# Four-layer trunk: recurrent mixer, gated feed-forward, sparse attention, gated feed-forward

A Trainium2 kernel in Tile, and a series of changes to it. Each change is traced through the code, then its result is given.

`trunk` chains four generators, `rwkv`, `ffn`, `dsa` and `ffn`, and `drive` interleaves the start of each with the end of the one before it. `rwkv` works on four units, two sequence halves by two head groups. The string `CFG['order']` fixes the order in which their stages are traced: projections, low-rank terms, triangular inverse (`invert`) and the chunked state recurrence (`wkv`). Large products split float32 operands into a high and a low float32r part and sum three matmuls in PSUM, while ScalarE, VectorE and GpSimd split, evacuate and normalise. Tiles share slots by tag. A tile takes its slot at its first write, and the scheduler derives semaphores from the recorded reads and writes.

## The inputs

The reference program's inputs, by name, type and shape:

~~~text
x: float32 [1, 1024, 1024]
ln_g: float32 [2, 2, 1024]
ln_b: float32 [2, 2, 1024]
rwkv_mix: float32 [1, 6, 1024]
rwkv_w_rkv: float32 [1, 3, 1024, 1024]
rwkv_w0: float32 [1, 1024]
rwkv_w1: float32 [1, 1024, 64]
rwkv_w2: float32 [1, 64, 1024]
rwkv_a0: float32 [1, 1024]
rwkv_a1: float32 [1, 1024, 64]
rwkv_a2: float32 [1, 64, 1024]
rwkv_v0: float32 [0, 1024]
rwkv_v1: float32 [0, 1024, 32]
rwkv_v2: float32 [0, 32, 1024]
rwkv_g1: float32 [1, 1024, 160]
rwkv_g2: float32 [1, 160, 1024]
rwkv_k_k: float32 [1, 1024]
rwkv_k_a: float32 [1, 1024]
rwkv_r_k: float32 [1, 16, 64]
rwkv_lnx_g: float32 [1, 1024]
rwkv_lnx_b: float32 [1, 1024]
rwkv_w_o: float32 [1, 1024, 1024]
dsa_w_in: float32 [1, 1024, 456]
dsa_q_norm_g: float32 [1, 256]
dsa_kv_norm_g: float32 [1, 128]
dsa_w_uq: float32 [1, 256, 1024]
dsa_w_uk: float32 [1, 16, 64, 128]
dsa_w_uv: float32 [1, 16, 128, 64]
dsa_w_qidx: float32 [1, 256, 512]
dsa_kidx_g: float32 [1, 64]
dsa_kidx_b: float32 [1, 64]
dsa_w_o: float32 [1, 1024, 1024]
rel_bias: float32 [32, 16]
ffn_w_up: float32 [2, 1024, 5632]
ffn_conv_w: float32 [2, 3, 5632]
ffn_conv_b: float32 [2, 5632]
ffn_w_down: float32 [2, 2816, 1024]
~~~

## The kernel

This version passes the check below. Parts that the changes do not touch are left out, as marked.

~~~python
import math
from contextlib import ExitStack, nullcontext
import concourse.bass as bass
import concourse.tile as tile
from concourse import mybir
F32 = mybir.dt.float32
F32R = mybir.dt.float32r
BF16 = mybir.dt.bfloat16
AF = mybir.ActivationFunctionType
ALU = mybir.AluOpType
AX = mybir.AxisListType
D = 1024
T = 1024
KT = 8
E05 = math.exp(-0.5)
ALPHA = 4.0 ** 0.25
LN_EPS = 1e-5
GN_EPS = 64e-5
F_FF = 2816
NF = F_FF // 128
V_MIX, V_W0, V_A0, V_KK, V_KA, V_RK = 0, 48, 56, 64, 72, 80
V_CW, V_CB = 88, 88 + 2 * 3 * 44
V_END = V_CB + 2 * 44
B_LG, B_LB, B_LN = 0, 1, 2
class Ctx:
    pass
class Rows:
    def __init__(self, pool, name):
        self.tiles = [pool.tile([128, D], F32, name=f"{name}_{i}") for i in range(8)]
    def __getitem__(self, idx):
        r, c = idx if isinstance(idx, tuple) else (idx, slice(None))
        return self.tiles[r.start // 128][:, c]
def f32(ap):
    return ap.bitcast(F32)
def split(k, raw, hi, lo, hi_eng="a", lo_eng="p"):
    nc = k.nc
    if hi_eng == "a":
        nc.scalar.copy(hi, raw)
    elif hi_eng == "v":
        nc.vector.tensor_copy(hi, raw)
    else:
        nc.gpsimd.tensor_scalar(hi, raw, 1.0, 0.0, ALU.mult, ALU.add)
    eng = nc.vector if lo_eng == "v" else nc.gpsimd
    eng.tensor_tensor(lo, raw, f32(hi), ALU.subtract)
def mm3(k, ps, lhs, rhs, start, stop, **kw):
    mm = k.nc.tensor.matmul
    mm(ps, lhs[0], rhs[0], start=start, stop=False, **kw)
    mm(ps, lhs[0], rhs[1], start=False, stop=False, **kw)
    mm(ps, lhs[1], rhs[0], start=False, stop=stop, **kw)
def rstd_of(k, pool, var, n, eps, scale=1.0, tag="rs"):
    nc = k.nc
    ve = pool.tile([128, n], F32, name="ve", tag=tag + "v", bufs=2)
    nc.vector.tensor_scalar(ve, var, scale, eps, ALU.mult, ALU.add)
    rs = pool.tile([128, n], F32, name="rs", tag=tag + "r", bufs=2)
    nc.gpsimd.tensor_tensor(rs, ve, k.mhalf[:, :n], ALU.pow)
    return rs
def layer_norm_rows(k, pool, res, g, b, out, eng="pp", sums=None, junk=None):
    nc = k.nc
    def tiny(name, n=1):
        return pool.tile([128, n], F32, name=name, tag=name, bufs=2)
# ... lines 61 to 84 left out
def load_rows(k, pool, idx, tag, bufs):
    t = pool.tile([128, D], F32, name=f"row{idx}", tag=tag, bufs=bufs)
    k.nc.sync.dma_start(t, k.bvec[idx : idx + 1, :].to_broadcast([128, D]))
    return t
def wsplit(k, u, ap, n=512, lo_eng="v", raw=None):
    raw = (raw or u)("wr")[:, :n]
    lo, hi = u("wl", F32R)[:, :n], u("wh", F32R)[:, :n]
    k.nc.sync.dma_start(raw, ap)
    split(k, raw, hi, lo, "a", lo_eng)
    return hi, lo
def out_z(k, acc, Z, z, g):
    zt = [z(tt, g) for tt in range(4)]
    for i in range(4):
        pt = acc("zt")
        for tt in range(4):
            k.nc.tensor.transpose(pt[:, tt * 128 : (tt + 1) * 128], zt[tt][:, i * 128 : (i + 1) * 128], k.ident)
        split(k, pt, Z[:, 0, i], Z[:, 1, i], "a", "v")
    return Z
def residual(k, r, src, row, ch, ps):
    k.nc.sync.dma_start(r, src[row : row + 128, ch * 512 : (ch + 1) * 512])
    k.nc.vector.scalar_tensor_tensor(r, r, ALPHA, ps, ALU.mult, ALU.add)
def norm_store(k, pool, r, lnw, dst, row, eng="pp", **kw):
    layer_norm_rows(k, pool, r, *lnw, r, eng, **kw)
    for ch in range(2):
        k.nc.sync.dma_start(dst[row : row + 128, ch * 512 : (ch + 1) * 512], r[ch])
# ... lines 110 to 130 left out
    def w_of(kt, ch, u, lo_eng):
        return wsplit(k, u, w_ap[kt * 128 : (kt + 1) * 128, ch * 512 : (ch + 1) * 512], lo_eng=lo_eng, raw=raw)
    def part(tt, ch, kt, w):
        Zk = Z[kt // 4][:, :, kt % 4, tt * 128 : tt * 128 + 128]
        mm3(k, a[tt, ch], (Zk[:, 0], Zk[:, 1]), w, kt == 0, kt == KT - 1)
# ... lines 136 to 163 left out
def run(gen, n=1 << 30):
    for _ in range(n):
        if next(gen, gen) is gen:
            return
# ... lines 168 to 176 left out
def chain(*gens):
    for g in gens:
        yield from g
def once(f, *args):
    f(*args)
    yield
PHASE = 1024
SKEW = 576
class Even:
    def __init__(self, tc, name, first=False, **kw):
        self.parts, self.first, self.odd = [], first, {}
        for n in ("odd", ""):
            cm = tc.tile_pool(name=name + n, bufs=1, reuse_waits="tile", **kw)
            self.parts.append((cm, cm.__enter__()))
    def tile(self, shape, dtype, name, tag=None, bufs=1):
        n = mybir.dt.size(dtype)
        for x in shape[1:]:
            n *= x
        kw = dict(name=name, tag=tag, bufs=bufs) if tag else dict(name=name)
        if n % PHASE == 0 and tag not in self.odd:
            return self.parts[1][1].tile(shape, dtype, **kw)
        key = tag or name
        self.odd[key] = max(self.odd.get(key, 0), -(-n // 32) * 32 * bufs)
        return self.parts[0][1].tile(shape, dtype, **kw)
    def close(self):
        rest = (SKEW * self.first - sum(self.odd.values())) % PHASE
        if rest:
            self.parts[0][1].tile([128, rest // 4], F32, name="rest")
        for cm, _ in reversed(self.parts):
            cm.__exit__(None, None, None)
class Pools:
    def __init__(self, tc):
        self.tc, self.open = tc, {}
    def add(self, name, **kw):
        return Even(self.tc, name, **kw)
    def psum(self, name, **kw):
        cm = self.tc.tile_pool(name=name, bufs=1, reuse_waits="tile", space=bass.MemoryType.PSUM, **kw)
        pool = cm.__enter__()
        self.open[id(pool)] = cm
        return pool
    def close(self, *pools):
        for p in pools:
            if isinstance(p, Even):
                p.close()
            else:
                self.open.pop(id(p)).__exit__(None, None, None)
CFG = {'order': 'k0 r0 a0 A0 v0 l0 x0 d0 b0 i0 x1 l1 w0 W0 r1 d1', 'da': 'p', 'db': 'p', 'kk': 'p', 'uv': 'a', 'go': 'v', 'gz': 'p', 'wr': 'pppv', 'wk': 'vp', 'wv': 'pv', 'xl': 'ppp', 'xp': 'vppppppp', 'p1': 'q0 w q5 i4 t1 at i5', 'n1': 27, 'n2a': 26, 'n2b': 19, 'n3': 20, 'n4': 12, 'qp': 2, 'lag': 2, 'cm': 'pppp', 'phc': 'aaaa', 'olc': 'a', 'qm': 'av', 'quq': 'p', 'quk': 'v', 'sh': 16, 'tc': 'a', 'kve': 'a', 'cB': 'a', 'cU': 'a', 'cY': 'a', 'cV': 'aaaa', 'cR': 'aaaa', 'cT': 'a', 'cM': 'a', 'cUV': 'v', 'sq': 'a', 'kkE': 'a', 'pfl': 'n', 'l2': 'v', 'l1': 'v', 'wo0': 'vppvppvp', 'wl': 'ppvv', 'wl2': 'v', 'wl3': 'vv', 'gz2': 'v', 'yq': 'a', 'pfo': 0, 'pf0': 0, 'pf1': 1, 'pf2': 2, 'dwo0': 'pppppppp', 'dwl': 'vvvv', 'dwl2': 'v', 'dwl3': 'vv', 'tke': 'av', 'rt': 'f2 l0 z f0 f1 p0 p2 l1 f3 p1 p3 p4 l2 l4 l5 l3', 'dt': 'l0 a z l1 p0 p4 p2 p3 p1 l5 l2 l3 l4', 'eT1': 'pvpvvvpv', 'eT3': 'pvpvpppv', 'fs0': 'x0 x1 y1 y0 x2 y2 x3 y3 r0 r1 u0 r3 u3 r2 u4 u6 u2 u7 u5 u1', 'fs1': 'x0 y0 x1 x3 y1 x2 y2 r0 u0 y3 r1 r2 u1 r3 u3 u4 u2 u5 u6 u7', 'eT2': 'vvvvvvvv', 'e22': 'vvvvvvvv', 'eR': 'vvvvvvvv', 'tkp': 'vv', 'kvs': 1, 'ln0': 'pp', 'ln1': 'vv', 'ln2': 'pppppppv', 'ln3': 'pppppppv', 'ln4': ['pp', 'pp'], 'gl': 2, 'ga': '0g1g', 'dl0': 'pppppvppp'}
CP = lambda k, n: k.nc.vector.tensor_copy if n == "v" else k.nc.scalar.copy
def rwkv(k, src, dst):
    nc, tc = k.nc, k.tc
    E = lambda n: nc.vector if CFG[n] == "v" else nc.gpsimd
    pools = Pools(tc)
    P_, M_ = pools.add("rw", first=True, side="left"), pools.add("rwm", side="left")
    PS = pools.psum("rwps")
    DR = k.dram
    zs = Rows(DR, "zs")
    gsc = DR.tile([2, 160, 512], F32, name="gsc")
    def u(name, dt=F32):
        return P_.tile([128, 512], dt, name=name, tag="u", bufs=k.NU)
    def t(name, dt=F32):
        return M_.tile([128, 512], dt, name=name, tag="t", bufs=5)
    def w4(name, shape):
        return P_.tile(shape, F32, name=name, tag="w", bufs=1)
    def acc(name):
        return PS.tile([128, 512], F32, name=name, tag="acc", bufs=4)
    def mi(name):
        return PS.tile([128, 512], F32, name=name, tag="mi", bufs=1)
    def ud(name):
        return PS.tile([128, 512], F32, name=name, tag="ud", bufs=1)
    def stp(name):
        return PS.tile([128, 512], F32, name=name, tag="st", bufs=2)
    maskA = M_.tile([128, 128], F32, name="maskA")
    nc.sync.dma_start(maskA, k.c_maskA)
    selB = M_.tile([40, 4, 128], F32R, name="selB")
# ... lines 251 to 253 left out
    bsel = M_.tile([128, 2], F32, name="bsel")
    nc.sync.dma_start(bsel, k.c_bsel)
    smask = M_.tile([128, 512], F32, name="smask")
    nc.vector.memset(smask, 1.0)
    nc.vector.memset(smask.rearrange("p (c i) -> p c i", i=64)[:, :, 0:1], 0.0)
    omka = M_.tile([128, 8], F32, name="omka")
    nc.vector.tensor_scalar(omka, k.vec[:, V_KA : V_KA + 8], -1.0, 1.0, ALU.mult, ALU.add)
    omm = M_.tile([128, 48], F32, name="omm")
    nc.vector.tensor_scalar(omm, k.vec[:, V_MIX : V_MIX + 48], -1.0, 1.0, ALU.mult, ALU.add)
    SB = [M_.tile([128, 4, 2, 64], F32, name=f"S{g}") for g in range(2)]
    for z in SB:
        nc.gpsimd.memset(z, 0.0)
    wa2 = M_.tile([128, 1024], F32, name="wa2")
    nc.sync.dma_start(wa2[:64], k.w_w2[:64])
    nc.sync.dma_start(wa2[64:], k.w_a2[64:])
    halo = M_.tile([128, 8], F32, name="halo")
# ... lines 270 to 272 left out
    def load_x(hf):
        xT = P_.tile([128, 8, 513], F32, name="xT", tag="xT", bufs=1)
        nc.vector.tensor_copy(xT[:, :, 0:1], halo[:, :, None])
        for tt in range(4):
            for g in range(2):
                xr = u(f"xr{tt}")
                row = (hf * 4 + tt) * 128
                nc.sync.dma_start(xr, src[row : row + 128, g * 512 : (g + 1) * 512])
                pt = acc("pt")
                for i in range(4):
                    nc.tensor.transpose(pt[:, i * 128 : (i + 1) * 128], xr[:, i * 128 : (i + 1) * 128], k.ident)
                o = xT[:, 4 * g : 4 * g + 4, 1 + 128 * tt : 129 + 128 * tt]
                iv = pt.rearrange("p (a b) -> p a b", a=4)
                if g == 0:
                    nc.scalar.copy(o, iv)
                else:
                    nc.vector.tensor_copy(o, iv)
        if hf == 0:
            nc.vector.tensor_copy(halo[:, :, None], xT[:, :, 512:513])
        st[hf] = dict(xT=xT)
    def mixed(hf, kt, n, eng):
        xT = st[hf]["xT"]
        xm, lo, hi = t("xm"), u("xml", F32R), u("xmh", F32R)
        c = V_MIX + 8 * n + kt
        nc.scalar.activation(xm, xT[:, kt, 1:513], AF.Copy, scale=omm[:, c - V_MIX : c - V_MIX + 1])
        nc.vector.scalar_tensor_tensor(xm, xT[:, kt, 0:512], k.vec[:, c : c + 1], xm, ALU.mult, ALU.add)
        split(k, xm, hi, lo, "a", eng)
        return hi, lo
    def wtile(ap, n=512, lo_eng="v"):
        return wsplit(k, u, ap, n, lo_eng, raw)
    def raw(name):
        return P_.tile([128, 512], F32, name=name, tag="raw", bufs=3)
    def lora1(hf):
        xT = st[hf]["xT"]
        a = [acc("la") for _ in range(4)]
        for kt in range(KT):
            xx = t("xx")
            nc.vector.tensor_tensor(xx, xT[:, kt, 0:512], xT[:, kt, 1:513], ALU.subtract)
            w = raw("wl1")[:, :288]
            nc.sync.dma_start(w, k.w_l1[kt * 128 : (kt + 1) * 128, :])
            xm = {}
            for n in (3, 4, 5):
                xm[n] = u("xm")
                c = V_MIX + 8 * n + kt
                nc.vector.scalar_tensor_tensor(
                    xm[n], xx, k.vec[:, c : c + 1], xT[:, kt, 1:513], ALU.mult, ALU.add
                )
            for b, n, c0, c1, p0 in ((0, 3, 0, 64, 0), (1, 4, 64, 128, 64), (2, 5, 128, 256, 0), (3, 5, 256, 288, 96)):
                nc.tensor.matmul(
                    a[b][p0 : p0 + c1 - c0], w[:, c0:c1], xm[n], start=kt == 0, stop=kt == KT - 1
                )
        h = M_.tile([128, 512], F32, name="h", tag="h", bufs=1)
        nc.scalar.activation(h[:64], a[0][:64], AF.Tanh)
        nc.scalar.copy(h[64:], a[1][64:])
        tg = t("tg")
        nc.scalar.activation(tg, a[2], AF.Sigmoid)
        nc.sync.dma_start(gsc[hf, 0:128], tg)
        tg2 = t("tg2")
        nc.scalar.activation(tg2[96:], a[3][96:], AF.Sigmoid)
        nc.sync.dma_start(gsc[hf, 128:160], tg2[96:])
        st[hf].update(h=h)
    ahead = {}
    PF = [CFG['pf0'], CFG['pf1'], CFG['pf2']]
    kept = {}
    def pair(key, make, again):
# ... lines 338 to 343 left out
        if again:
            kept[key] = DR.tile([2, 128, 512], F32, name="kept_" + "_".join(map(str, key)))
# ... lines 346 to 349 left out
        def w():
            return wtile(
                k.w_rkv[n, kt * 128 : (kt + 1) * 128, g * 512 : (g + 1) * 512],
                lo_eng=(p_ := CFG[("wr", "wk", "wv")[n]])[kt % len(p_)],
            )
# ... lines 355 to 358 left out
    def prefetch(hf, n, g, m):
        for kt in range(m):
            ahead[hf, n, g, kt] = operands(hf, n, g, kt)
# ... lines 362 to 373 left out
    def vproj(hf, g):
        a = proj(hf, 2, g, True)
        if g == 0 and CFG["pfl"] == "n":
            prefetch(hf, 0, 1, PF[0])
        v = un[hf, g]["v"] = []
        for tt in range(4):
            v.append(M_.tile([128, 512], F32, name="v", tag="v", bufs=4))
            CP(k, CFG["cV"][tt])(v[tt], a[tt])
    def slot(ap, x):
        return ap.rearrange("p (c x i) -> p c x i", x=2, i=64)[:, :, x, :]
    def v2(ap):
        return ap.rearrange("p (c i) -> p c i", i=64)
    def lora2(hf, g):
        h_ = st[hf]
        AR = P_.tile([128, 4, 1024], F32, name="AR", tag="AR", bufs=2)
        BK = P_.tile([128, 4, 1024], F32, name="BK", tag="BK", bufs=1)
# ... lines 390 to 397 left out
    def decays(hf, g):
        s = un[hf, g]
        AR, BK = s["AR"], s["BK"]
        PC = M_.tile([128, 4, 8], F32, name="PC", tag="PC", bufs=2)
# ... lines 402 to 419 left out
    def head_sums(ps, src_, i):
        for tt in range(4):
            nc.tensor.matmul(
                ps[:, tt, 2 * i : 2 * i + 2], src_[:, tt * 128 : (tt + 1) * 128], bsel, start=True, stop=True
            )
    def kproj(hf, g):
        s = un[hf, g]
        AR, BK = s["AR"], s["BK"]
# ... lines 428 to 448 left out
        rn = M_.tile([128, 4, 8], F32, name="rn", tag="rn", bufs=1)
# ... lines 450 to 454 left out
        rnb = M_.tile([40, 512], F32R, name="rnb", tag="rnb", bufs=1)
# ... lines 456 to 462 left out
    def bonus(hf, g):
        s = un[hf, g]
        AR, BK = s["AR"], s["BK"]
        bon = M_.tile([128, 4, 8], F32, name="bon", tag="bon", bufs=2)
# ... lines 467 to 478 left out
    def rproj(hf, g):
        AR = un[hf, g]["AR"]
        a = proj(hf, 0, g, False)
        prefetch(hf, 1, g, PF[1])
        for i in range(4):
            CP(k, CFG["cR"][i])(slot(AR[:, i], 1), v2(a[i]))
    def prep(hf, g, half):
        s = un[hf, g]
        AR, BK = s["AR"], s["BK"]
        if half == 0:
            s["MA"], s["B"] = [], []
        for c in range(4 * half, 4 * half + 4):
            cs = slice(128 * c, 128 * c + 128)
            if c % 4 == 0:
                MA = M_.tile([128, 4, 8, 128], F32, name="MA", tag="MA", bufs=2)
# ... lines 494 to 504 left out
            B = M_.tile([128, 4, 128], F32, name="B", tag="B", bufs=8)
# ... lines 506 to 510 left out
    def invert(hf, g):
        s = un[hf, g]
        Ln = [m.rearrange("p c a i -> p (c a) i") for m in s["MA"]]
        Lt = P_.tile([128, 32, 32], F32, name="Lt", tag="Lt", bufs=1)
        for sub in range(2):
            for b in range(2):
                q = slice(64 * sub + 32 * b, 64 * sub + 32 * b + 32)
                nc.vector.transpose(
                    Lt[q], Ln[sub][64 + 32 * b : 96 + 32 * b, :, 32 * b : 32 * b + 32].rearrange("p n i -> p i n")
                )
        tmp = M_.tile([128, 256], F32, name="ltmp")
        for j in range(1, 31):
            n = 31 - j
            tv = tmp[:, : n * j].rearrange("p (n j) -> p n j", j=j)
            nc.vector.tensor_tensor(
                tv,
                Lt[:, j + 1 :, j : j + 1].to_broadcast([128, n, j]),
                Lt[:, j : j + 1, :j].to_broadcast([128, n, j]),
                ALU.mult,
            )
            nc.vector.tensor_tensor(Lt[:, j + 1 :, :j], Lt[:, j + 1 :, :j], tv, ALU.add)
        nc.vector.memset(Lt.rearrange("p a b -> p (a b)")[:, 0:1024:33], 1.0)
        for sub in range(2):
            L = Ln[sub]
            TX = w4("TX", [128, 32, 32])
            nc.vector.transpose(
                TX[64:96].rearrange("p n j -> p j n"), Lt[64 * sub : 64 * sub + 32].rearrange("p i j -> p j i")
            )
            for b in range(2):
                q = slice(64 + 32 * b, 96 + 32 * b)
                tr = nc.vector.transpose(
                    L[q, :, 32 * b : 32 * b + 32].rearrange("p n i -> p i n"),
                    Lt[64 * sub + 32 * b : 64 * sub + 32 * b + 32],
                )
            if sub == 0:
                inverted.append(tr)
            for o in (0, 16):
                ps = (mi if o else ud)("xps").rearrange("p (n i) -> p n i", i=32)
                for n in range(16):
                    nc.tensor.matmul(ps[96:, n], L[64:96, o + n, 32:64], TX[64:96, o + n], start=True, stop=True)
                CP(k, CFG["cT"])(TX[96:, o : o + 16], ps[96:])
            for o in (0, 16):
                ps = (mi if o else ud)("tps").rearrange("p (n i) -> p n i", i=32)
                for n in range(16):
                    nc.tensor.matmul(ps[64:96, n], TX[96:, o + n], L[96:, o + n, 32:64], start=True, stop=True)
                CP(k, CFG["cM"])(L[64:96, o : o + 16, 32:64], ps[64:96])
    def uv_fill(hf, g, c):
        s = un[hf, g]
        if c == 0:
            s["UV"] = []
            s["lgb"] = [M_.tile([128, 512], F32, name=n, tag=n, bufs=1) for n in ("lg", "lb")]
            for j, z in ((B_LG, 0), (B_LB, 1)):
                nc.sync.dma_start(
                    s["lgb"][z], k.bvec[j : j + 1, 512 * g : 512 * g + 512].to_broadcast([128, 512])
                )
        q, tt = c % 2, c // 2
        UV = M_.tile([128, 8, 64], F32, name="UV", tag="UV", bufs=2)
        v = s["v"][tt]
        v3 = v.rearrange("p (a v) -> p a v", v=64)
        (nc.scalar.copy(UV[:64], v3[64 * q : 64 * q + 64]) if CFG["uv"] == "a" else E("uv").tensor_scalar(UV[:64], v3[64 * q : 64 * q + 64], 1.0, 0.0, ALU.mult, ALU.add))
        nc.gpsimd.memset(UV[64:], 0.0)
        if q == 1:
            nc.gpsimd.tensor_tensor(v3, v3, s["bon"][:, tt, :, None].to_broadcast([128, 8, 64]), ALU.mult)
            nc.gpsimd.tensor_tensor(v, v, s["lgb"][1], ALU.add)
        return UV
    def wkv(hf, g, c):
        s = un[hf, g]
        MA, B, AR = s["MA"][c // 4][:, c % 4], s["B"][c], s["AR"]
        q, tt = c % 2, c // 2
        if q == 0:
            s["y"] = M_.tile([128, 512], F32, name="y", tag="y", bufs=2)
        S = SB[g]
        UV = s["UV"].pop(0) if c else uv_fill(hf, g, 0)
        sp = stp("sps").rearrange("p (a v) -> p a v", v=64)
        for i in range(8):
            m = 128 if i == 0 else 64
            nc.tensor.matmul(sp[:m, i], MA[:, i, :m], UV[:, i], start=i == 0, stop=False, skip_group_check=True)
        for i in range(4):
            nc.tensor.matmul(
                sp[:, 2 * i : 2 * i + 2], AR[:, i, 128 * c : 128 * c + 128], S[:, i], start=False, stop=i == 3,
                skip_group_check=True,
            )
        if c < 7:
            s["UV"].append(uv_fill(hf, g, c + 1))
        U0 = M_.tile([128, 8, 64], F32, name="U0", tag="U0", bufs=1)
        CP(k, CFG["cU"])(U0[64:], sp[:64])
        ups = PS.tile([128, 8, 64], F32, name="ups", tag="ud", bufs=1)
        for i in range(8):
            nc.tensor.matmul(ups[64:, i], MA[64:, i, :64], U0[64:, i], start=True, stop=True)
        CP(k, CFG["cUV"])(UV[64:], ups[64:])
        dps = PS.tile([128, 4, 64], F32, name="dps", tag="ud", bufs=1)
        for i in range(4):
            for h in range(2):
                hs = slice(64 * h, 64 * h + 64)
                nc.tensor.matmul(dps[hs, i], B[:, i, hs], UV[:, 2 * i + h], start=True, stop=True)
        for h in range(2):
            hs = slice(64 * h, 64 * h + 64)
            nc.vector.tensor_tensor(S[hs, :, h], S[hs, :, h], dps[hs], ALU.add)
            last = nc.vector.tensor_tensor(
                S[hs, :, h], S[hs, :, h], s["PC"][hs, :, c : c + 1].to_broadcast([64, 4, 64]), ALU.mult
            )
        for i in range(8):
            r0 = 64 if i == 0 else 0
            nc.tensor.matmul(
                sp[64:, i], MA[r0:, i, 64:], UV[r0:, i], start=False, stop=True, skip_group_check=True
            )
        CP(k, CFG["cY"])(s["y"][64 * q : 64 * q + 64], sp[64:].rearrange("p a v -> p (a v)"))
        if c >= 2 and q == 0:
            gnorm_out(hf, g, tt - 1, last)
        if q == 1:
            gnorm(hf, g, tt)
        if c == 7:
            gnorm_out(hf, g, 3, None)
    def gnorm(hf, g, tt):
        s = un[hf, g]
        y = s["y"]
        y3 = y.rearrange("p (a v) -> p a v", v=64)
        mu = M_.tile([128, 8], F32, name="mu", tag="gnm", bufs=3)
        nc.vector.tensor_reduce(mu, y3, AX.X, ALU.add)
        nc.vector.tensor_scalar(mu, mu, -1.0 / 64, None, ALU.mult)
        nc.vector.tensor_tensor(y3, y3, mu[:, :, None].to_broadcast([128, 8, 64]), ALU.add)
        sq = M_.tile([128, 512], F32, name="ysq", tag="tg", bufs=1)
        if CFG["yq"] == "a":
            nc.scalar.activation(sq, y, AF.Square)
        else:
            E("yq").tensor_tensor(sq, y, y, ALU.mult)
        vs = M_.tile([128, 8], F32, name="vs", tag="gvs", bufs=3)
        nc.vector.tensor_reduce(vs, sq.rearrange("p (a v) -> p a v", v=64), AX.X, ALU.add)
        s["gn"] = y, rstd_of(k, M_, vs, 8, GN_EPS, 1.0 / 64, tag="gn")
    def gnorm_out(hf, g, tt, after):
        s = un[hf, g]
        y, rs = s["gn"]
        y3 = y.rearrange("p (a v) -> p a v", v=64)
        z = s["v"][tt]
        with tc.issue_after(after.ins) if after is not None else nullcontext():
            nc.vector.tensor_tensor(y3, y3, rs[:, :, None].to_broadcast([128, 8, 64]), ALU.mult)
            E("go").tensor_tensor(y, y, s["lgb"][0], ALU.mult)
# ... lines 648 to 650 left out
    def post(hf):
# ... lines 652 to 680 left out
        def prep_z(g, tag, bufs, acc=acc):
            Z = P_.tile([128, 2, 4, 512], F32R, name="Z", tag=tag, bufs=bufs)
            return out_z(k, acc, Z, lambda tt, g: z(tt, g, acc), g)
        lnw = lambda: [load_rows(k, P_, B_LN + i, t_, 1) for i, t_ in enumerate(("w", "Lt"))]
        def res():
            if hf and k.rows:
                r = k.rows()
                return [r[:, :512], r[:, 512:]]
            return [u("res"), u("res")]
        def finish(Z):
# ... lines 691 to 694 left out
            def wlate(name, dt=F32):
                if not spare:
                    room = P_.tile([128, 8, 512], F32R, name="wl", tag="AR", bufs=2)
                    spare.extend(room[:, i] for i in range(8))
                return spare.pop(0)
# ... lines 700 to 703 left out
    units = [(hf, g) for hf in range(2) for g in range(2)]
    order = CFG["order"].split()
    def stage(n, i):
        if not 0 <= i < 4:
            return
        un_ = units[i]
        if n == "x":
            if un_[1] == 0:
                load_x(un_[0])
                with tc.issue_after(inverted[-1].ins) if inverted else nullcontext():
                    lora1(un_[0])
        elif n == "w":
            for c in range(4):
                wkv(*un_, c)
        elif n == "W":
            for c in range(4, 8):
                wkv(*un_, c)
        elif n in "aA":
            prep(*un_, int(n == "A"))
        else:
            {"l": lora2, "r": rproj, "d": decays, "k": kproj, "v": vproj, "b": bonus, "i": invert}[n](*un_)
    done = set()
    for j in range(-1, 5):
        for o in order:
            n, i = o[0], j + int(o[1:])
            if (n, i) not in done and i >= 0:
# ... lines 730 to 732 left out
    z0, finish0 = post(0)
    Z0 = [z0(0, "AR", 2), z0(1, "BK", 1)]
    z1, finish1 = post(1)
    Z1 = [z1(0, "xT", 1)]
    first, last = finish0(Z0), finish1(Z1)
    k.psum = stp
    run(first, 17)
    for o in CFG["rt"].split():
        if o[0] == "p":
            yield
        elif o[0] == "z":
            Z1.append(z1(1, "BK", 1, stp))
        else:
            run(first if o[0] == "f" else last, 1)
    run(last)
    pools.close(PS, P_)
STRASSEN = {"11": "11", "12": "21", "S2": "T2", "S1": "T1", "S3": "T3", "S4": "22", "22": "T4"}
def ffn(k, layer, src, dst):
# ... lines 751 to 753 left out
    P_ = pools.add(f"ffp{layer}", first=layer == 1, side=near)
    L_ = N_ = None
    bufs = {"P": (3, 12), "L": (4, 0), "N": (0, 6)} if layer == 0 else {"P": (2, 12), "L": (5, 0), "N": (0, 7)}
    hd = [k.dram.tile([2, 128, T], F32, name=f"hd{layer}_{i}") for i in range(NF // 2)]
    def t4(name, dt=F32, pool=None, shape=(128, 1024)):
        pool = pool or P_
        return pool.tile(list(shape), dt, name=name, tag="t", bufs=bufs["P" if pool is P_ else "N"][1])
    def big(name, pool, shape=(128, 2, 4, 512), dt=F32R):
        return pool.tile(list(shape), dt, name=name, tag="big", bufs=bufs["P" if pool is P_ else "L"][0])
    def sm(name):
        return N_.tile([128, 2, 512], F32, name=name, tag="sm", bufs=3)
    def sub(o, a, b, eng=None):
        (eng or nc.vector).tensor_tensor(o, a, b, ALU.subtract)
    X, raws = {}, {}
    def eng(n):
        return nc.vector if n == "v" else nc.gpsimd
# ... lines 770 to 786 left out
        def put(n, v, lo_eng):
            split(k, v, X[n][:, 0, :, sl], X[n][:, 1, :, sl], "a", lo_eng)
# ... lines 789 to 807 left out
    def x_rest(tt):
        sl = slice(128 * tt, 128 * tt + 128)
        for i, n in enumerate(("T3", "T4")):
            split(k, raws[tt][:, i], X[n][:, 0, :, sl], X[n][:, 1, :, sl], "a", CFG["eT3"][4 * layer + tt])
    W = {}
# ... lines 813 to 838 left out
    def w_mm(ps, f, n, x, start, stop):
        o = W[f].pop("o" + n)
        for kt in range(4):
            cs = slice(128 * kt, 128 * kt + 128)
            mm3(
                k, ps, (o[:, 0, cs], o[:, 1, cs]), (X[x][:, 0, kt], X[x][:, 1, kt]), start and kt == 0,
                stop and kt == 3, skip_group_check=True,
            )
    P = {}
    def bank(name, pool=None):
        return (pool or PX).tile([128, 512], F32, name=name, tag="b", bufs=4)
# ... lines 850 to 883 left out
    def gated(f):
        u = P.pop(f)["u"]
        gate, val = conv(u[0], f), conv(u[1], NF + f)
        nc.scalar.activation(gate, gate, AF.Silu)
        nc.vector.tensor_tensor(val, val, gate, ALU.mult)
        nc.sync.dma_start(hd[f // 2][f % 2], val)
# ... lines 890 to 893 left out
        def row():
            r = xrs[4 + len(xrs)] = t4("xr")
            return r
# ... lines 897 to 905 left out
    L_, N_ = pools.add(f"ffl{layer}", first=layer == 0, side=far), pools.add(f"ffn{layer}", side=far)
    PX, PY = pools.psum(f"ffpx{layer}", side="left"), pools.psum(f"ffpy{layer}", side="right")
# ... lines 908 to 918 left out
    def x_part(o):
        if o == "r":
            return x_rest(rest.pop(0))
        if o == "y":
            return run(half.pop(0))
        half.append(x_T(more.pop(0), lambda: bank("pt", two[0])))
        run(half[-1], 1)
        two.reverse()
# ... lines 927 to 931 left out
    AHEAD = 4
# ... lines 933 to 955 left out
    NPAIR, LAST = NF // 2, 2
# ... lines 957 to 986 left out
    def d_end(ps, hf, tt, ch):
        for p in range(NPAIR - LAST, NPAIR):
            d_mm(ps, hf, p, tt, ch)
        if ch == 1:
            sums[hf, tt] = L_.tile([128, 2], F32, name="lns", tag="lns", bufs=4)
# ... lines 992 to 995 left out
    def d_norm(hf, tt):
        r = [rows[hf][:, tt, 512 * ch : 512 * ch + 512] for ch in range(2)]
        kw = {} if layer else dict(
            sums=sums[hf, tt], junk=L_.tile([128, 512], BF16, name="lnj", tag="lnj", bufs=1)
        )
        norm_store(
            k, L_, r, lnw, dst, 128 * (4 * hf + tt), CFG["ln4"][layer] if (hf, tt) != (1, 3) else "pv", **kw
        )
# ... lines 1004 to 1009 left out
    for i, (hf, p) in enumerate(steps):
# ... lines 1011 to 1017 left out
        if p == 4:
# ... lines 1019 to 1021 left out
            for z in range(0 if lnw else 2):
                if layer == 0:
                    lnw.append(L_.tile([128, D], F32, name=f"lnw{z}"))
# ... lines 1025 to 1046 left out
def dsa(k, src, dst):
    nc, tc = k.nc, k.tc
    TOPK = 256
    NEG = -1e30
    pools = Pools(tc)
    P_, T_, PL = pools.add("dsp", side="right"), pools.add("dst", side="right"), pools.psum("dspl", side="right")
    zs = Rows(k.dram, "zd")
    def u(name, dt=F32):
        return P_.tile([128, 512], dt, name=name, tag="u", bufs=6)
    def tagged(pool, tag, bufs, cols=512):
        return lambda name, dt=F32: pool().tile([128, cols], dt, name=name, tag=tag, bufs=bufs)
    p_, m_ = lambda: P_, lambda: M_
    qr, ph_, qw = tagged(p_, "qr", 2), tagged(p_, "ph", 3), tagged(m_, "qw", 4)
    cm_, ol_ = tagged(m_, "cm", 3, 256), tagged(m_, "ols", 1)
    def w4(name, shape=(128, 1024), dt=F32):
        return P_.tile(list(shape), dt, name=name, tag="tmp", bufs=8)
    def ps_tile(tag, name):
        bufs = {"l": 4, "tp": 2, "o": 1, "ol": 1}[tag]
        return (PL if tag == "l" else PS).tile([128, 512], F32, name=name, tag=tag, bufs=bufs)
    def acc(name):
        return ps_tile("l", name)
    def big(name, shape):
        return P_.tile(list(shape), F32R, name=name, tag="big", bufs=3)
    def small(name, n, dt=F32, bufs=4, pool=None):
        return (pool or M_).tile([128, n], dt, name=name, tag=name, bufs=bufs)
    rows = {}
    def x_load(tt):
        rows[tt] = []
        for g in range(2):
            xr = u("xr")
            nc.sync.dma_start(xr, src[tt * 128 : tt * 128 + 128, 512 * g : 512 * g + 512])
            rows[tt].append(xr)
    wqk = k.dram.tile([8, 2, 128, 512], F32, name="wqk")
    uq = T_.tile([128, 8, 256], F32, name="uq", tag="toep", bufs=1)
    nc.sync.dma_start(uq, k.w_uq.rearrange("p (h c) -> p h c", h=8))
    for h4 in range(2):
        uk = u("uk")
        nc.sync.dma_start(uk, k.w_uk[:, 512 * h4 : 512 * h4 + 512])
        for g in range(2):
            gs = slice(64 * g, 64 * g + 64)
            for kt in range(2):
                ps = acc("wqk")
                for h in range(4):
                    hc = slice(128 * h, 128 * h + 128)
                    nc.tensor.matmul(
                        ps[:, hc], uq[gs, 4 * h4 + h, 128 * kt : 128 * kt + 128], uk[gs, hc], start=True, stop=True
                    )
                o, lo = u("wqk"), u("wqkl", F32R)
                nc.scalar.activation(o, ps, AF.Copy, scale=0.125)
                hi = ph_("wqkh", F32R)
                split(k, o, hi, lo, "a", CFG["quq"])
                for j, w in enumerate((hi, lo)):
                    nc.sync.dma_start(wqk[4 * g + 2 * h4 + kt, j], f32(w))
    win = []
    for kt in range(KT):
        wt = w4("win", (128, 2, 512), F32R)
        raw = qr("wr")
        nc.sync.dma_start(raw[:, :456], k.w_in[kt * 128 : (kt + 1) * 128, :])
        split(k, raw[:, :456], wt[:, 0, :456], wt[:, 1, :456], "a", "pv"[kt % 2])
        win.append(wt)
    grow = ph_("grow")
    nc.sync.dma_start(grow, k.dsa_rows[0:1, :].to_broadcast([128, 512]))
    kv = P_.tile([128, 8, 128], F32, name="kv")
    widx = P_.tile([128, 8, 8], F32, name="widx")
    yield
    xt, hts = {}, {}
    def x_T(tt):
        if tt % 2 == 0:
            xt[tt // 2] = big("X", (128, 2, 8, 256))
        X = xt[tt // 2]
        for g in range(2):
            pt = acc("pt")
            for i in range(4):
                nc.tensor.transpose(
                    pt[:, i * 128 : (i + 1) * 128], rows[tt][g][:, i * 128 : (i + 1) * 128], k.ident
                )
            pv = pt.rearrange("p (a b) -> p a b", a=4)
            sl = (slice(4 * g, 4 * g + 4), slice(128 * (tt % 2), 128 * (tt % 2) + 128))
            nc.scalar.copy(X[:, 0, sl[0], sl[1]], pv)
            nc.vector.tensor_tensor(X[:, 1, sl[0], sl[1]], pv, f32(X[:, 0, sl[0], sl[1]]), ALU.subtract)
    def w_in(t8):
        X = xt[t8 // 2]
        ps = acc("win")
        tsl = slice(128 * (t8 % 2), 128 * (t8 % 2) + 128)
        for kt in range(KT):
            mm3(
# ... lines 1133 to 1135 left out
        va = small("va", 3, pool=P_)
        junk = qr("junk")
        nc.scalar.activation(junk[:, :256], ps[:, :256], AF.Square, scale=1.0 / 16, accum_out=va[:, 0:1])
        nc.scalar.activation(
            junk[:, 256:384], ps[:, 256:384], AF.Square, scale=128.0 ** -0.5, accum_out=va[:, 1:2]
        )
        st = small("st", 6, pool=P_)
# ... lines 1143 to 1149 left out
        if t8 == 0:
            hts[8] = T_.tile([128, 4, 512], F32, name="hn", tag="wq", bufs=1)
# ... lines 1152 to 1155 left out
        )
        nc.vector.tensor_scalar(hn[:, 384:448], ps[:, 384:448], mv[:, 0:1], rs[:, 2:3], ALU.subtract, ALU.mult)
        nc.vector.tensor_scalar(widx[:, t8, :], ps[:, 448:456], 8.0 ** -0.5 * 0.125, None, ALU.mult)
        nc.vector.tensor_tensor(hn[:, 384:448], hn[:, 384:448], grow[:, 384:448], ALU.mult)
        nc.vector.tensor_tensor(hn[:, 384:448], hn[:, 384:448], grow[:, 448:512], ALU.add)
        nc.vector.tensor_copy(hn[:, 448:512], hn[:, 384:448])
        if CFG["kve"] == "a":
            return nc.scalar.copy(kv[:, t8], hn[:, 256:384])
        return (nc.vector if CFG["kve"] == "v" else nc.gpsimd).tensor_scalar(kv[:, t8], hn[:, 256:384], 1.0, 0.0, ALU.mult, ALU.add)
    def h_T(t8):
        pt = acc("ht")
        for i in range(4):
            nc.tensor.transpose(pt[:, i * 128 : (i + 1) * 128], hts[t8][:, i * 128 : (i + 1) * 128], k.ident)
        pv = pt.rearrange("p (a b) -> p a b", a=4)
        ksl = slice(128 * t8, 128 * t8 + 128)
        nc.scalar.copy(XTh[:, :, ksl], pv)
        nc.vector.tensor_tensor(XTl[:, :, ksl], pv, f32(XTh[:, :, ksl]), ALU.subtract)
    done = [None]
    LAG = CFG['lag']
    pend = []
    for tt in range(8):
        pend.append((x_T, tt))
        if tt:
            pend.append((w_in, tt - 1))
    pend += [(w_in, 7)]
    def early(n):
        for _ in range(n):
            f, tt = pend.pop(0)
            r = f(tt)
            if f is w_in:
                done[0] = r
    for tt in range(8):
        x_load(tt)
        if tt >= LAG:
            early(2)
        yield
    M_, PS = pools.add("dsm", first=True, side="left"), pools.psum("dsps", side="left")
    XTh = M_.tile([128, 4, 1024], F32R, name="XTh")
    XTl = M_.tile([128, 4, 1024], F32R, name="XTl")
    early(len(pend) - 2)
    for tt in range(4):
        h_T(tt)
    def w_in_rest():
        early(1)
        yield
        for tt in (4, 5):
            h_T(tt)
        early(1)
        yield
        for tt in (6, 7):
            h_T(tt)
        yield
    wq_ = T_.tile([128, 4, 512], F32R, name="wq", tag="wq", bufs=1)
    wq = []
    for kt in range(2):
        raw = qr("wr")
        nc.sync.dma_start(raw, k.w_qidx[kt * 128 : (kt + 1) * 128, :])
        wq.append((wq_[:, 2 * kt], wq_[:, 2 * kt + 1]))
        split(k, raw, *wq[kt], "a", "p")
    c31 = M_.tile([128, 16], F32, name="c31")
    nc.sync.dma_start(c31, k.c31[0:1, :].to_broadcast([128, 16]))
    toep = []
    def load_toep(g, after):
        t_ = T_.tile([128, 8, 256], F32, name="toep", tag="wq" if g else "toep", bufs=1)
        toep.append(t_)
        nc.sync.dma_start(t_, k.toep[:, 8 * g : 8 * g + 8])
        for h in range(0, 8, 2):
            with tc.issue_after(after.ins):
                nc.gpsimd.tensor_tensor(
                    t_[:, h : h + 2], t_[:, h : h + 2],
# ... lines 1226 to 1228 left out
    wuv = M_.tile([128, 16, 64], F32, name="wuv")
    nc.sync.dma_start(wuv, k.w_uv)
    cmask = M_.tile([128, 256], F32, name="cmask")
# ... lines 1232 to 1236 left out
    QS = {}
# ... lines 1238 to 1256 left out
    def indexer(b):
        W = 128 * (b + 1)
        s = M_.tile([128, W], F32, name=f"sc{b}")
# ... lines 1260 to 1284 left out
    def topk(blocks):
        tag = f"_{blocks[0]}"
        st = []
        def cj():
            return M_.tile([128, 1024], I16, name="cj", tag="cj", bufs=2)
        def tiny(s, name, dt=F32):
            return M_.tile([128, 1], dt, name=f"{name}{s['i']}{tag}")
        def half(s, dt, i):
            return sc[s["b"]].bitcast(dt).rearrange("p (a b) -> p a b", b=2)[:, :, i]
        def search(s, keys, first, lim):
# ... lines 1295 to 1308 left out
        def block(s):
            W, act = s["W"], s["act"]
            h = s["h"] = M_.tile([128, 1024], I16, name="top", tag=f"top{s['i']}", bufs=1)[:, :W]
            lk = M_.tile([128, 1024], U16, name="low", tag=f"low{s['i']}", bufs=1)[:, :W]
# ... lines 1313 to 1356 left out
    def qabs(pr, g):
        Q = big("Q", (128, 2, 8, 256))
# ... lines 1359 to 1385 left out
    def logits(b, g, g4):
        W = 128 * (b + 1)
        near = min(W, 256)
        far = W - near
        Q = qa[b // 2, g]
# ... lines 1391 to 1427 left out
    def kv_split():
        for i in range(2):
            hi = M_.tile([128, 512], F32R, name="kvh", tag=f"top{i}", bufs=1)
            lo = M_.tile([128, 512], F32R, name="kvl", tag=f"low{i}", bufs=1)
            split(k, kv[:, 4 * i : 4 * i + 4].rearrange("p a b -> p (a b)"), hi, lo, "a", "p")
            kvs.append((hi, lo))
    def values(b, g, g4):
# ... lines 1435 to 1440 left out
        for kt in range(b + 2):
            if kt <= b:
# ... lines 1443 to 1447 left out
                if kvs:
                    ph[kt] = ph_("ph", F32R), M_.tile([128, 512], F32R, name="pl", tag="cj", bufs=2)
# ... lines 1450 to 1479 left out
        def z(tt, g):
            if (4 * hf + tt, g) == (7, 1):
                return live["z"]
            zt = u("zt")
            row = (hf * 4 + tt) * 128
            nc.sync.dma_start(zt, zs[row : row + 128, 512 * g : 512 * g + 512])
            return zt
        return out_z(k, ps, big("Z", (128, 2, 4, 512)), z, g)
    def res():
        r = k.rows() if k.rows else w4("res")
        return [r[:, :512], r[:, 512:]]
    def lnw():
        return [load_rows(k, P_, B_LN + 4 + i, "tmp", 8) for i in range(2)]
    units = [(2 * pr + bb, g, g4) for pr in range(4) for g in range(2) for bb in range(2) for g4 in range(2)]
    def attention(u0, u1, n1):
        for n in range(u0, u1):
            if n == 0:
# ... lines 1497 to 1533 left out
    Z = [z_of(0, g, acc) for g in range(2)]
# ... lines 1535 to 1539 left out
    def wlate(name, dt=F32):
        if name == "wr":
            return u(name)
        if not spare:
            room = [big("wl", (128, 8, 512))] + [
                T_.tile([128, 4, 512], F32R, name="wl", tag=t_, bufs=1) for t_ in ("toep", "wq")
# ... lines 1546 to 1549 left out
    Z = [z_of(1, 0, acc)]
# ... lines 1551 to 1566 left out
_INS = ["x", "w_rkv", "w_l1", "w_w2", "w_a2", "w_g2", "w_g2s", "w_wo", "w_up", "w_down", "w_in", "w_qidx", "w_uq", "w_uk", "w_uv", "w_wo2", "toep", "c31",
        "dsa_rows", "vecs", "bvec", "c_ident", "c_maskA",
        "c_selB", "c_bsel"]
_BUCKET_STARTS = [0, 1, 2, 3, 4, 5, 6, 7, 8, 9, 10, 11, 12, 13, 14, 15, 16, 19, 21, 24, 27, 31, 35, 40, 46, 52, 59, 67,
                  77, 87, 99, 113]
def host_layout(i):
    import numpy as np
    A = lambda n: np.asarray(i[n])
# ... lines 1575 to 1614 left out
    o["c_maskA"] = np.tile(np.concatenate([lt, le], 1), (2, 1))
# ... lines 1616 to 1624 left out
def setup(tc, args, es):
# ... lines 1626 to 1631 left out
    k.dram = es.enter_context(tc.tile_pool(name="scratch", bufs=1, space=bass.MemoryType.DRAM))
    C = es.enter_context(tc.tile_pool(name="consts", bufs=1, reuse_waits="tile"))
    k.ident = C.tile([128, 128], F32, name="ident")
    k.nc.sync.dma_start(k.ident, k.c_ident)
    k.vec = C.tile([128, V_END], F32, name="vec")
    k.nc.sync.dma_start(k.vec, k.vecs)
    k.mhalf = C.tile([128, 16], F32, name="mhalf")
    k.nc.gpsimd.memset(k.mhalf, -0.5)
    return k
def trunk(tc, *args):
    with ExitStack() as es:
        k = setup(tc, args[:-1], es)
        out = args[-1]
        x1, x2, x3 = (Rows(k.dram, f"x{i}") for i in (1, 2, 3))
        drive([rwkv(k, k.x, x1), ffn(k, 0, x1, x2), dsa(k, x2, x3), ffn(k, 1, x3, out)])
def drive(phases):
    for i, ph in enumerate(phases):
        next(ph)
        if i:
            for _ in phases[i - 1]:
                next(ph)
            if i < len(phases) - 1:
                next(ph)
    run(phases[-1])
def kernel(**inputs):
# ... lines 1657 to 1664 left out
    for name in _INS:
        a = _np.ascontiguousarray(host[name])
        arrays[f"in_{name}_dram"] = a
        args.append(nc.dram_tensor(f"in_{name}_dram", a.shape, _mybir.dt.from_np(a.dtype), kind="ExternalInput").ap())
    args.append(nc.dram_tensor("out_0_dram", (T, D), F32, kind="ExternalOutput").ap())
# ... lines 1670 to 1674 left out
~~~

## The check

Each version is built for the chip and then run in the instruction-level simulator with its race detector on. The run must end, and the outputs must be finite and agree with the reference within bounds. A version can fail by a data race (a PSUM bank conflict among them), a semaphore race, a deadlock, NaN or inf, wrong values, a read of memory that it has not written, or a refusal by the build. The simulator fills memory that was never written with NaN and refuses most reads of bytes that still belong to an earlier tile. Tile gives a tile its slot at its first write; tiles of one tag take their slots in the order in which the code first writes them, while other ready work may be reordered; a deadlock over slots is found when the kernel is built.

## Change 1, to the kernel above

~~~diff
--- before.py
+++ after.py
@@ -710,8 +710,7 @@
         if n == "x":
             if un_[1] == 0:
                 load_x(un_[0])
-                with tc.issue_after(inverted[-1].ins) if inverted else nullcontext():
-                    lora1(un_[0])
+                lora1(un_[0])
         elif n == "w":
             for c in range(4):
                 wkv(*un_, c)
~~~

The change removes the `issue_after` block around `lora1(un_[0])`, so that its vector instructions carry no ordering edge to the last entry of `inverted`. Two things are to be checked: whether the first writes and releases of the `acc`, `u`, `t` and `raw` tiles form no cycle once `lora1` may overlap `invert`, and whether every hazard on `xT` and `h` is covered by tracked dependencies without that edge.

`invert` first-writes tiles of the tags `Lt`, `w`, `mi` and `ud`, and the untagged `ltmp`. `lora1` first-writes `acc`, `u`, `t`, `raw` and `h`. The two sets share no tag. The four `la` tiles fill the four `acc` slots, and the `kt` loop asks for no fifth. Each of its eight trips takes one `xx`, one `wl1` and three `xm`, all read by that trip's own vector instructions and four matmuls. Four ScalarE instructions after the loop empty the banks. Neither function waits for a slot that the other holds, so overlap closes no circle.

The removed edge started at `tr`, a transpose that reads `Lt` and writes `L`, a view of `s["MA"]`. It touches neither `xT` nor `h`. `load_x`, called on the line before, writes `xT`, and `lora1` reads `xT[:, kt, 0:512]` and `xT[:, kt, 1:513]`, which are recorded write-then-read pairs with semaphores. `h` has one slot, so its first write, by ScalarE, waits until every accessor of the earlier `h` is done. The edge bound only vector instructions and guarded none of this.

Verdict: it passes the check.

Result: the version passed the check.

## Change 2, to the kernel above

~~~diff
--- before.py
+++ after.py
@@ -542,8 +542,6 @@
                     L[q, :, 32 * b : 32 * b + 32].rearrange("p n i -> p i n"),
                     Lt[64 * sub + 32 * b : 64 * sub + 32 * b + 32],
                 )
-            if sub == 0:
-                inverted.append(tr)
             for o in (0, 16):
                 ps = (mi if o else ud)("xps").rearrange("p (n i) -> p n i", i=32)
                 for n in range(16):
~~~

The change deletes the lines in `invert` that append the `sub == 0` transpose `tr` to `inverted`. Two things are to be checked: whether every use of `inverted` is correct when the list stays empty, and whether `lora1` for the second half, issued under `nullcontext()`, can obtain its `acc`, `u`, `t` and `h` slots without a circular wait against `invert`.

The list is read in `tc.issue_after(inverted[-1].ins) if inverted else nullcontext()`. Python tests `inverted` first and evaluates `inverted[-1]` only when the list has an entry, so an empty list selects `nullcontext()` and raises nothing. Stage `x` of unit 0 takes this branch in any case, since it is traced at `j = -1`, before the first `invert`. Without the `append`, `tr` is an unread name, and the transposes themselves are still issued.

The second `lora1` comes from `x1` at `j = 1`, which is unit 2. `lora2(0, 0)` and `lora2(0, 1)`, which take `st[0]` as `h_`, are traced at `j = -1` and `j = 0`, so the single `h` slot waits only for earlier work. `lora1` takes four `acc` tiles out of four and needs no fifth before its closing ScalarE instructions release them. Its `u` and `t` tiles are read inside the function. `invert` draws on `Lt`, `w`, `mi`, `ud` and `ltmp`, none of them a tag of `lora1`, so no wait leads back from one to the other.

Verdict: it passes the check.

Result: the version passed the check.

## Change 3, to the kernel above

~~~diff
--- before.py
+++ after.py
@@ -260,7 +260,7 @@
     nc.vector.tensor_scalar(omka, k.vec[:, V_KA : V_KA + 8], -1.0, 1.0, ALU.mult, ALU.add)
     omm = M_.tile([128, 48], F32, name="omm")
     nc.vector.tensor_scalar(omm, k.vec[:, V_MIX : V_MIX + 48], -1.0, 1.0, ALU.mult, ALU.add)
-    SB = [M_.tile([128, 4, 2, 64], F32, name=f"S{g}") for g in range(2)]
+    SB = [M_.tile([128, 4, 64], F32, name=f"S{g}") for g in range(2)]
     for z in SB:
         nc.gpsimd.memset(z, 0.0)
     wa2 = M_.tile([128, 1024], F32, name="wa2")
@@ -586,10 +586,12 @@
             m = 128 if i == 0 else 64
             nc.tensor.matmul(sp[:m, i], MA[:, i, :m], UV[:, i], start=i == 0, stop=False, skip_group_check=True)
         for i in range(4):
-            nc.tensor.matmul(
-                sp[:, 2 * i : 2 * i + 2], AR[:, i, 128 * c : 128 * c + 128], S[:, i], start=False, stop=i == 3,
-                skip_group_check=True,
-            )
+            for h in range(2):
+                hs = slice(64 * h, 64 * h + 64)
+                nc.tensor.matmul(
+                    sp[:, 2 * i + h], AR[hs, i, 128 * c : 128 * c + 128], S[hs, i], start=False, stop=i == 3,
+                    skip_group_check=True,
+                )
         if c < 7:
             s["UV"].append(uv_fill(hf, g, c + 1))
         U0 = M_.tile([128, 8, 64], F32, name="U0", tag="U0", bufs=1)
@@ -603,12 +605,8 @@
             for h in range(2):
                 hs = slice(64 * h, 64 * h + 64)
                 nc.tensor.matmul(dps[hs, i], B[:, i, hs], UV[:, 2 * i + h], start=True, stop=True)
-        for h in range(2):
-            hs = slice(64 * h, 64 * h + 64)
-            nc.vector.tensor_tensor(S[hs, :, h], S[hs, :, h], dps[hs], ALU.add)
-            last = nc.vector.tensor_tensor(
-                S[hs, :, h], S[hs, :, h], s["PC"][hs, :, c : c + 1].to_broadcast([64, 4, 64]), ALU.mult
-            )
+        nc.vector.tensor_tensor(S, S, dps, ALU.add)
+        last = nc.vector.tensor_tensor(S, S, s["PC"][:, :, c : c + 1].to_broadcast([128, 4, 64]), ALU.mult)
         for i in range(8):
             r0 = 64 if i == 0 else 0
             nc.tensor.matmul(
~~~

The change stores each state in `SB` as `[128, 4, 64]`, splits the state matmul into two 64-row matmuls per `i`, and updates `S` with two full-partition instructions. Two things are to be checked: whether the matmuls from both row halves accumulate correctly into the shared bank of `sp`, and whether the full-width `S` update from `dps` and `PC` gives each head the block-diagonal form's values.

`stp("sps")` makes `sp` a [128, 512] float32 tile: 2 KiB per partition, one bank. At `i = 0` the new loop issues `AR[0:64]` with `S[0:64, 0]` into `sp[:, 0]`, then `AR[64:128]` with `S[64:128, 0]` into `sp[:, 1]`. Each contracts 64 rows, so the stationary operands sit in two row tiles of one tiling. Each output spans 128 partitions by 64 columns, so both write all four quadrants of that bank.

The columns are disjoint, and so are the rows of `AR` and `S` that are read, so neither matmul depends on the other's bytes, and the code puts no semaphore wait between the two. The Trainium skill's page "TensorE: Matmul & The Clock Gate" states that matmuls in different row groups run concurrently, starting about 4 ns apart. Its page "PSUM — Partial Sum Buffer" states that different row tiles may not access one bank at once, and that software must synchronise them. Issue order does not, so the pair collides.

The `S` update holds: `dps[hs, i]` and `S[hs, i]` both carry head `2 * i + h`, and `PC` is applied per partition. It comes after the colliding pair.

Verdict: it fails with a data race.

Result: the version failed with a data race.

~~~text
PsumBankConflict: PSUM bank conflict (core 0): PE WRITE(sps_1680) and the earlier PE WRITE(sps_1680) both use PSUM bank 5, partitions 0-31, and nothing orders them: the earlier instruction is PE instruction #658 and engine PE is only synchronized with PE instructions through #614. PSUM collision: two Tensor Engine matmuls from different row tiles (stationary operands at SBUF partitions 0 and 64, tiling mode 64x128) write the same PSUM bank quadrant (partitions 0-127 and 0-127) without ordering. The PE array runs different row tiles of one tiling mode concurrently; on trn2 this is NRT error 1004 (PSUM_COLLISION) at 4 or more fp32 columns per matmul and silently wrong sums at 1-2 columns. Order the two with a semaphore wait, or put them on different banks. (neuron-cc's scheduler fences such pairs, in a pass concourse does not run; Tile serializes the accesses to each PSUM bank.)
[cut]
~~~
